# A change to a kernel

A Trainium2 kernel in Tile. Each change is traced through the code before it is run; then its result is given, and at the end why.

## The inputs

From the reference program:

~~~python
D_MODEL = 1024
BATCH = 1
SEQ = 256
DEPTH = 2
GRID_W = 64
CTX_LEN = 256
N_EVEN = (DEPTH + 1) // 2
N_ODD = DEPTH // 2
RMS_EPS = 1e-6
HEAD_DIM = 64
CONV_CH = D_MODEL // 2
CONV_K = 3
ATT_Q_HEADS = (D_MODEL // 2) // HEAD_DIM
ATT_KV_HEADS = ATT_Q_HEADS // 4
ATT_GROUP = ATT_Q_HEADS // ATT_KV_HEADS
ATT_Q_DIM = ATT_Q_HEADS * HEAD_DIM
ATT_KV_DIM = ATT_KV_HEADS * HEAD_DIM
IN_SPLITS = (CONV_CH, 2 * CONV_CH, 3 * CONV_CH, 3 * CONV_CH + ATT_Q_DIM, 3 * CONV_CH + ATT_Q_DIM + ATT_KV_DIM)
IN_PROJ_DIM = 3 * CONV_CH + ATT_Q_DIM + 2 * ATT_KV_DIM
Q_BLOCK = 128
ATT_SCALE = HEAD_DIM ** -0.5
ROPE_THETA = 10000.0
ROPE_AXIS_DIM = HEAD_DIM // 2
RWKV_HEAD = 64
RWKV_HEADS = D_MODEL // RWKV_HEAD
DECAY_LORA = 64
ICLR_LORA = 64
GATE_LORA = 128
GN_EPS = 64e-5
L2_EPS = 1e-12
PEER_HEADS = 8
PEER_NKEYS = 128
PEER_EXPERTS = PEER_NKEYS * PEER_NKEYS
PEER_TOPK = 16
PEER_QDIM = 256
PEER_HALF = PEER_QDIM // 2
PEER_CHUNK = 128
~~~

The reference program's inputs, by name, type and shape:

~~~text
x: float32 [1, 256, 1024]
c: float32 [1, 1024]
ctx: float32 [1, 256, 1024]
c_ctx: float32 [1024]
ada_w: float32 [2, 1024, 6144]
ada_b: float32 [2, 6144]
norm1_g: float32 [2, 1024]
norm2_g: float32 [2, 1024]
ev_w_in: float32 [1, 1024, 2304]
ev_conv_w: float32 [1, 3, 512]
ev_q_gain: float32 [1, 64]
ev_k_gain: float32 [1, 64]
ev_w_out: float32 [1, 1024, 1024]
od_mu: float32 [1, 6, 1024]
od_w_r: float32 [1, 1024, 1024]
od_w_k: float32 [1, 1024, 1024]
od_w_v: float32 [1, 1024, 1024]
od_w_o: float32 [1, 1024, 1024]
od_g1: float32 [1, 1024, 128]
od_g2: float32 [1, 128, 1024]
od_k_k: float32 [1, 1024]
od_k_a: float32 [1, 1024]
od_r_k: float32 [1, 16, 64]
od_w0: float32 [1, 2, 1024]
od_w1: float32 [1, 2, 1024, 64]
od_w2: float32 [1, 2, 64, 1024]
od_a0: float32 [1, 2, 1024]
od_a1: float32 [1, 2, 1024, 64]
od_a2: float32 [1, 2, 64, 1024]
od_gn_w: float32 [1, 1024]
od_gn_b: float32 [1, 1024]
peer_wq: float32 [2, 1024, 2048]
peer_keys: float32 [2, 8, 2, 128, 128]
peer_u: float32 [2, 16384, 1024]
peer_v: float32 [2, 16384, 1024]
~~~

## The kernel

This version passes the check below. Parts that the changes do not touch are left out, as marked.

~~~python
import numpy as np
from contextlib import ExitStack
import concourse.bass as bass
import concourse.tile as tile
from concourse import mybir
F32 = mybir.dt.float32
F32R = mybir.dt.float32r
F16 = mybir.dt.float16
F8 = mybir.dt.float8e4
U32 = mybir.dt.uint32
AF = mybir.ActivationFunctionType
ALU = mybir.AluOpType
AX = mybir.AxisListType
PSUM = bass.MemoryType.PSUM
D = 1024
# ... lines 16 to 18 left out
def make_consts():
# ... lines 20 to 28 left out
    tok = np.arange(256)
    inv = (np.float32(10000.0) ** (-np.arange(0, 32, 2, dtype=np.float32) / np.float32(32))).astype(np.float32)
    row, col = (tok // 64).astype(np.float32), (tok % 64).astype(np.float32)
# ... lines 32 to 50 left out
    where, at = {}, 0
# ... lines 52 to 58 left out
class TopK:
    def __init__(self, k, pool, name):
        self.k, self.pl, self.name = k, pool, name
# ... lines 62 to 64 left out
    def keys(self, hd, b, sc):
        V = self.k.V
        for c in range(2):
            M, X = self.M[:, b, 2 * hd + c], self.X[:, b, 2 * hd + c]
            s2 = self.pl.tile([128, 128], F32, name="s2", bufs=2)
            V.max(M[:, 0:8], sc[:, c])
            V.max_index(X[:, 0:8], M[:, 0:8], sc[:, c])
            V.match_replace(s2, M[:, 0:8], sc[:, c], -3e38)
            V.max(M[:, 8:16], s2)
            V.max_index(X[:, 8:16], M[:, 8:16], s2)
    def pair(self, q):
        k = self.k
        V = k.V
        def tile(shape, dt, name):
            return self.pl.tile([128] + shape, dt, name=name)
# ... lines 80 to 123 left out
            p1 = tile([16, 16, 4], F16, "pr")
# ... lines 125 to 140 left out
        g2 = tile([16, 16, 4], F16, "ge")
# ... lines 142 to 150 left out
    def finish(self, it):
        k = self.k
        for b in range(2):
# ... lines 154 to 158 left out
            k.Y.dma_start(it[:, :, 128 * b:128 * b + 128], iT)
R2 = [slice(0, 64), slice(64, 128)]
def do(gen):
    while True:
        try:
            next(gen)
        except StopIteration as e:
            return e.value
# ... lines 167 to 188 stand in the diff
        self.dsel = k.cst[f"dsel{kn}"]
    def twin(self):
        other = object.__new__(type(self))
        other.__dict__.update(self.__dict__)
        return other
    def at(self, tag):
        return dict(tag=tag) if self.lean else {}
    def load(self, k0):
        k, st, kn, dr, pl, I = self.k, self.st, self.kn, self.dr, self.pl, self.k.I
        Y = k.Y
        self.k0 = k0
        ks, fs = slice(k0, k0 + kn), slice(128 * k0, 128 * (k0 + kn))
        tk = slice(256 * st, 256 * st + 256)
        self.kT = pl.tile([128, kn, 256], F32, name="kT")
        Y.dma_start(self.kT, dr["k"][:, ks, tk])
        if st:
            self.rT = pl.tile([128, kn, 256], F32, name="rT")
            Y.dma_start(self.rT, dr["r"][:, ks, tk])
        self.w2 = pl.tile([128, 128 * kn], F32, name="w2")
        self.a2 = pl.tile([128, 128 * kn], F32, name="a2")
        Y.dma_start(self.w2, I["od_w2"][0].rearrange("d l n -> (d l) n")[:, fs])
        Y.dma_start(self.a2, I["od_a2"][0].rearrange("d l n -> (d l) n")[:, fs])
    def keys(self):
        k, kn, pl, k0 = self.k, self.kn, self.pl, self.k0
        V, S, P, T = k.V, k.S, k.P, k.T
        self.kk = pl.tile([128, kn, 256], F32, name="kk")
        sq = pl.tile([128, 2 * kn, 256], F32, name="sq", tag="lvw") if self.lean else pl.tile([128, kn, 256], F32, name="sq", tag="th")
        for j in range(kn):
            S.activation(self.kk[:, j], self.kT[:, j], AF.Copy, scale=self.cols["k_k"][:, k0 + j:k0 + j + 1])
            S.activation(sq[:, j], self.kk[:, j], AF.Square)
        yield
        p = k.mm()
        for j in range(kn):
            for b in range(2):
                o = 2 * (kn * b + j)
                T.matmul(p[:, o:o + 2], lhsT=sq[:, j, 128 * b:128 * b + 128], rhs=k.cst["half"], start=True, stop=True)
        n = 4 * kn
        rs = pl.tile([128, 2, n], F32, name="rs")
        V.tensor_scalar(rs[:, 0], p[:, 0:n], L2_EPS, None, op0=ALU.add)
        P.tensor_tensor(rs[:, 1], rs[:, 0], k.mhalf[:, :n], ALU.pow)
        rw = pl.tile([128, 2, kn, 2, 64], F32, name="rw", tag="tmp" if self.lean else "cum")
        S.activation(rw.rearrange("p b k h j -> p (b k h) j"), rs[:, 1, :, None].to_broadcast([128, n, 64]), AF.Copy, scale=0.5)
        yield
        yield
        p = k.mm()
        for j in range(kn):
            for b in range(2):
                T.transpose(p[:, 256 * j + 128 * b:256 * j + 128 * b + 128], rw[:, b, j].rearrange("p h j -> p (h j)"), k.ident)
        kkf = self.kk.rearrange("p k n -> p (k n)")
        V.tensor_mul(kkf, kkf, p[:, :256 * kn])
# ... lines 239 to 252 stand in the diff
    def prep_all(self, d):
        k, st, kn, nz, A, pl = self.k, self.st, self.kn, self.nz, self.A, self.pl
# ... lines 255 to 262 stand in the diff
            th, ta = tha[:, 0], tha[:, 1]
        else:
            th = pl.tile([128, kn, 256], F32, name="th")
            ta = pl.tile([128, kn, 256], F32, name="ta")
        for j in range(kn):
            p = k.mm()
            f = slice(128 * j, 128 * j + 128)
            r, dd = (R2[d], 0) if self.lean else (slice(0, 128), d)
            T.matmul(p[:, 0:256], lhsT=self.w2[r, f], rhs=self.lwa[r, dd, 0], start=True, stop=True)
            T.matmul(p[:, 256:512], lhsT=self.a2[r, f], rhs=self.lwa[r, dd, 1], start=True, stop=True)
            ck = slice(k0 + j, k0 + j + 1)
            S.activation(th[:, j], p[:, 0:256], AF.Tanh, bias=cols["w0"][:, d, ck], scale=0.5)
            S.activation(ta[:, j], p[:, 256:512], AF.Tanh, bias=cols["a0"][:, d, ck], scale=0.5)
        thf = th.rearrange("p k n -> p (k n)")
        V.tensor_scalar(thf, thf, 1.0, None, op0=ALU.add)
        if self.lean:
            ck = pl.tile([128, 2, kn, 256], F32, name="ck", tag="lvw")
# ... lines 280 to 291 left out
        px = pl.tile([128, kn, 4, 64], F32, name="pdx", tag="tmp" if self.lean else "th").rearrange("p k c t -> p (k c) t")
# ... lines 293 to 299 left out
        self.px[d] = px
# ... lines 301 to 306 left out
        S.activation(cf, cf, AF.Exp, scale=0.5 * KAPPA)
        bk = pl.tile([128, kn, 4, 2, 64], F32, name="bk")
# ... lines 309 to 314 left out
        V.scalar_tensor_tensor(ta, ta, 1.0, self.kk, op0=ALU.add, op1=ALU.mult)
        V.tensor_mul(b8[:, :, 0], ta.rearrange("p k (c t) -> p (k c) t", t=64), c8)
        self.ks[d], self.bk[d] = kd, bk
    def prep_z(self, d):
        k8 = self.kk.rearrange("p k (c t) -> p (k c) t", t=64)
        px = self.px[d]
        self.z_set(d, 0, lambda z, r: self.k.V.scalar_tensor_tensor(z, k8[r], -2.0, px[r], op0=ALU.mult, op1=ALU.mult))
# ... lines 322 to 327 left out
    def blocks(self, d):
        k, st, kn, nz, A, pl = self.k, self.st, self.kn, self.nz, self.A, self.pl
        V, S, P, T = k.V, k.S, k.P, k.T
        U = self.units
        b8 = self.bk[d].rearrange("p k c m s -> p (k c) m s")
        AM = self.AM[d] = A.tile([128, 2, kn, 4, nz, 64], F32, name=f"AM{d}")
# ... lines 334 to 347 left out
        tok = self.tok[d] = A.tile([128, kn, 4, 128], F32, name=f"tok{d}")
# ... lines 349 to 355 left out
        for hh in range(2):
# ... lines 357 to 359 left out
    def bonus_sum(self):
        k, kn = self.k, self.kn
        ks = self.ks
        k.P.tensor_tensor(ks[0], ks[0], ks[1], ALU.add)
        p = k.mm()
        for j in range(kn):
            ck = slice(self.k0 + j, self.k0 + j + 1)
            k.V.scalar_tensor_tensor(ks[0][:, j], self.rT[:, j], self.cols["r_k"][:, ck], ks[0][:, j], op0=ALU.mult, op1=ALU.mult)
            for c in range(4):
                for r in R2:
                    k.T.matmul(p[r, kn * c + j:kn * c + j + 1], lhsT=ks[0][r, j, 64 * c:64 * c + 64], rhs=k.ones[r, 0:1],
                               start=True, stop=True)
        self.bonus = self.A.tile([128, 4, kn], F32, name="bonus")
        k.V.tensor_copy(self.bonus.rearrange("p c k -> p (c k)"), p[:, 0:4 * kn])
    def solve_begin(self):
        k, U = self.k, self.U
        V = k.V
        X = self.X = U.tile([128, 16, 2, 16], F32, name="X", tag="X0")
        V.transpose(X.rearrange("p t b s -> p (t b s)"), self.Ac.rearrange("p t u -> p (t u)"))
        L = self.L = U.tile([128, 16, 2, 16], F32, name="L", tag="X1")
        V.tensor_scalar(L, X, self.dsel[:, 0:1], None, op0=ALU.mult)
        for b in range(2):
            V.scalar_tensor_tensor(L[:, :, b], X[:, :, b].rearrange("p t s -> p s t"), self.dsel[:, 1:2], L[:, :, b],
                                   op0=ALU.mult, op1=ALU.add)
# ... lines 384 to 390 stand in the diff
    def solve_end(self):
        V, TT = self.k.V, self.TT
        self.X0 = self.U.tile([128, 16, 32], F32, name="X0", tag="X0")
        self.X1 = self.U.tile([128, 16, 32], F32, name="X1", tag="X1")
        V.transpose(self.X0.rearrange("p t (b c) -> p t b c", b=2), TT.rearrange("p b c t -> p t b c"))
        V.transpose(self.X1.rearrange("p t (b c) -> p t b c", b=2), TT.rearrange("p b c t -> p c b t"))
    def levels(self, d):
        k, U = self.k, self.units
# ... lines 399 to 405 stand in the diff
                            k.cst["blk"][:, None, :, None].to_broadcast(sh), ALU.mult)
        az = self.AM[d].rearrange("p h k c a t -> p h (k c) a t")
        def prod(lhs, rhs):
            p = k.mm()
            for u in range(U):
                for r in R2:
# ... lines 412 to 418 stand in the diff
            return x
        x = coupling(0)
# ... lines 421 to 427 stand in the diff
                yield
            yield
            n = 16 << lv
            def half(a, late):
                a = a.rearrange("p u (q e n) -> p u q e n", e=2, n=n)
                return a[:, :, :, 1 if late else 0]
            for dst, lhs, rhs, late in ((r16, w, r16, d == 0), (t16, r16, w, d == 1))[:2 - lv]:
                o = half(dst, late)
                V.tensor_add(o, o, half(prod(lhs, rhs), late))
            yield
    def rows(self, hh):
        return R2[hh]
    def tri(self, d, hh, j, c, a):
        return self.AM[d][:, hh, j, c, a]
    def zop(self, d, hh, j, c, a):
        return self.z[d][R2[hh], j, c, a]
# ... lines 444 to 455 stand in the diff
        heads = [(d, j, hh, R2[hh]) for d in range(2) for j in range(kn) for hh in range(2)]
        def at(p, d, j, r):
            o = 64 * (kn * d + j)
            return p[r, o:o + 64]
        def f4(p):
            return p[:, :N].rearrange("p (d k n) -> p d k n", d=2, k=kn)
        def tile(name):
            return pl.tile([128, 2, kn, 64], F32, name=name, bufs=2 if name == "state" else None)
        rhs = self.ps()
        for d, j, hh, r in heads:
            T.matmul(at(rhs, d, j, r), lhsT=self.tri(d, hh, j, cs[d], 0), rhs=self.UV[d][:, cs[d], j, hh],
                     start=d + j == 0, stop=S0 is None and d + j == kn)
        if S0 is not None:
            for d, j, hh, r in heads:
                T.matmul(at(rhs, d, j, r), lhsT=self.zop(d, hh, j, cs[d], 0), rhs=S0[self.rows(hh), d, j], start=False, stop=d + j == kn)
        rsb = self.right_side(f4(rhs))
        yield
        pu = self.ps()
        for d, j, hh, r in heads:
            T.matmul(at(pu, d, j, r), lhsT=self.rop(d, hh, 4 * j + cs[d]), rhs=rsb(d, hh, j), start=True, stop=True)
        for d in range(2):
            for hh in range(2):
                e = S.copy if hh == 0 else V.tensor_copy
                e(self.UV[d][R2[0], cs[d], :, hh], pu[R2[hh], 64 * kn * d:64 * kn * (d + 1)].rearrange("p (k n) -> p k n", k=kn))
        yield
        Sn = None
        if not last:
            pS = self.ps()
            for d, j, hh, r in heads:
                T.matmul(at(pS, d, j, r), lhsT=self.tok[d][:, j, cs[d], 64 * hh:64 * hh + 64], rhs=self.UV[d][:, cs[d], j, hh],
# ... lines 486 to 488 left out
            if S0 is not None:
                ts = Sn if self.lean else tile("ts")
                V.tensor_add(ts, S0, src)
                src = ts
# ... lines 493 to 499 stand in the diff
            for d, j, hh, r in heads:
                T.matmul(at(py, d, j, r), lhsT=self.tri(d, hh, j, cs[d], 1), rhs=self.UV[d][:, cs[d], j, hh], start=False, stop=d + j == kn)
# ... lines 502 to 505 left out
            else:
                V.tensor_add(yi, yi, f4(py))
# ... lines 508 to 514 stand in the diff
        sh4 = [128, 4, kn, 64]
        vh = pl.tile([128, 4, kn, 64], F32, name="vh", bufs=1)
        for hh in range(2):
            for j in range(kn):
                f = 128 * (self.k0 + j) + 64 * hh
                Y.dma_start(vh[R2[hh], :, j], self.dr["v"][:, 4:8, f:f + 64])
        gw = pl.tile([128, 2, kn, 64], F32, name="gnw", bufs=1)
        for i, nm in enumerate(("od_gn_w", "od_gn_b")):
            src = I[nm]
            for hh in range(2):
                Y.dma_start(gw[R2[hh], i], bass.AP(tensor=src.tensor, offset=src.offset + 128 * self.k0 + 64 * hh,
# ... lines 526 to 545 left out
        for c in range(4):
            for j in range(kn):
                for r in R2:
                    T.matmul(pv[r, j, c], lhsT=yc4[r, c, j], rhs=k.ident[r, r], start=True, stop=True)
        o = pl.tile([128, kn, 256], F32, name="yo", tag="tmp", bufs=1)
# ... lines 551 to 574 stand in the diff
            op(z[R2[hh], :, a, hh], R2[hh])
    def rows(self, hh):
        return slice(0, 128)
    def tri(self, d, hh, j, c, a):
        return self.AM[d][:, j, c, a, hh]
    def zop(self, d, hh, j, c, a):
        return self.z[d][:, j, c, a, hh]
    def rop(self, d, hh, u):
        return self.R[d][:, u, hh]
    def right_side(self, p):
        t = self.padded(2)
        for hh in range(2):
            (self.k.S.copy if hh == 0 else self.k.V.tensor_copy)(t[R2[hh], :, hh], p[R2[hh]].rearrange("p d k n -> p (d k) n"))
        return lambda d, hh, j: t[:, self.kn * d + j, hh]
    def blocks(self, d):
        k, st, kn, nz, A, pl = self.k, self.st, self.kn, self.nz, self.A, self.pl
        V, S, P, T = k.V, k.S, k.P, k.T
        U = self.units
        b8 = self.bk[d].rearrange("p k c m s -> p (k c) m s")
        z = self.z[d].rearrange("p k c a h t -> p (k c) a h t")
        AM = self.AM[d] = A.tile([128, kn, 4, nz, 2, 64], F32, name=f"AM{d}")
        n = 128 * nz
        per = min(512 // n, U)
        af = AM.rearrange("p k c a h t -> p (k c) (a h t)")
        zf = z.rearrange("p u a h t -> p u (a h t)")
        for q in range(U // per):
            p = k.mm()
            pv = p[:, :per * n].rearrange("p (u n) -> p u n", n=n)
# ... lines 603 to 608 stand in the diff
            p = k.mm()
# ... lines 610 to 615 stand in the diff
                            k.cst["blk"][R2[0], None, :, None].to_broadcast([64, U, 4, 16]), ALU.mult)
        V.tensor_reduce(self.Ac[:, :, U * d:U * d + U], tmp.rearrange("p u b t -> p t u b"), axis=AX.X, op=ALU.add)
    def levels(self, d):
        k, U = self.k, self.units
        V, S, P, T = k.V, k.S, k.P, k.T
        r16 = self.R[d] = self.Rz[d]
        t16 = self.padded(1)
        for dst, src, e in ((r16, (self.X0, self.X1)[d], V), (t16, (self.X1, self.X0)[d], P)):
            for hh in range(2):
                sh = [64, U, 4, 16]
                e.tensor_tensor(dst[R2[hh], :, hh].rearrange("p k (b t) -> p k b t", b=4),
                                src[R2[hh], :, U * d:U * d + U].rearrange("p t k -> p k t")[:, :, None, :].to_broadcast(sh),
                                k.cst["blk"][R2[hh], None, :, None].to_broadcast(sh), ALU.mult)
        az = self.AM[d].rearrange("p k c a h t -> p (k c) a h t")
        def prod(lhs, rhs):
            out = []
            for q in range(U // 4):
# ... lines 633 to 636 left out
                out.append(p)
            return out
        def coupling(lv):
            x = self.padded(0)
            for hh in range(2):
                P.tensor_tensor(x[R2[hh], :, hh], az[R2[0], :, 0, hh], k.cst[f"lm{lv + 1}"][R2[0], None, :].to_broadcast([64, U, 64]), ALU.mult)
            return x
        x = coupling(0)
# ... lines 645 to 651 stand in the diff
                x = coupling(1)
# ... lines 653 to 655 left out
            def half(a, late):
                a = a.rearrange("p u (q e n) -> p u q e n", e=2, n=n)
                return a[:, :, :, 1 if late else 0]
            for dst, lhs, rhs, late in ((r16, w, r16, d == 0), (t16, r16, w, d == 1))[:2 - lv]:
                for q, p in enumerate(prod(lhs, rhs)):
                    o = half(dst[:, 4 * q:4 * q + 4].rearrange("p u h n -> p u (h n)"), late)
                    V.tensor_add(o, o, half(p.rearrange("p (u n) -> p u n", u=4), late))
            yield
class K:
    def __init__(self, ctx, tc, I, out, dump=None, stop=None):
        self.ctx, self.tc, self.nc = ctx, tc, tc.nc
        self.I, self.out = I, out
        self._dump = dump or (lambda n, ap: None)
        self.stop = stop
        nc = tc.nc
        self.V, self.S, self.P, self.T, self.Y = nc.vector, nc.scalar, nc.gpsimd, nc.tensor, nc.sync
        self.c = ctx.enter_context(tc.tile_pool(name="consts", bufs=1, reuse_waits="tile"))
        self.dp = ctx.enter_context(tc.tile_pool(name="dram", bufs=1, space=bass.MemoryType.DRAM))
# ... lines 674 to 685 left out
        V, c = self.V, self.c
# ... lines 687 to 692 left out
        return self.ps.tile(list(shape), F32, name=name, tag="mm")
    def acc(self, shape=(128, 512), name="acc"):
        return self.ps.tile(list(shape), F32, name=name, tag="acc")
# ... lines 696 to 700 left out
        self.T.matmul(out, lhsT=ah, rhs=bh, start=start, stop=False)
        self.T.matmul(out, lhsT=al, rhs=bh, start=False, stop=False)
        self.T.matmul(out, lhsT=ah, rhs=bl, start=False, stop=stop)
    def strip(self, pool, w, c0, n=256, perm=False, lean=False, le=None, nh=2):
        nr, nh = (1, 1) if lean else (self.nraw, nh)
        wd = n if lean else 256
        raw = pool.tile([128, 8, wd], F32, name="wraw", bufs=nr)
# ... lines 708 to 717 left out
    def strips(self, pool, specs, ahead=1, **kw):
        q, left = [], list(specs)
# ... lines 720 to 734 left out
    def silu_c(self, pool):
        I = self.I
# ... lines 737 to 745 left out
        self.sc = self.c.tile([128, 8, 4], F32R, name="silu")
# ... lines 747 to 752 left out
    def ada(self, pool, wpool, layer, lean=False, grow=("grow", 1)):
        V, T, S, Y = self.V, self.T, self.S, self.Y
# ... lines 755 to 778 left out
        for ch in range(6):
            perm = ch in (3, 4)
            R = pool.tile([5, D], F32, name="adarow")
# ... lines 782 to 813 left out
        self.Y.dma_start(g, bass.AP(tensor=src.tensor, offset=src.offset, ap=[[0, 128], [1, n]]))
        return g
    def norm_T(self, pool, x, AB, n, st, dst, perm, tag="n_xr"):
# ... lines 817 to 829 left out
        for tp in range(4):
# ... lines 831 to 844 left out
    def layer0(self, hD, xD, iD):
        I, tc, V, S, P, T, Y = self.I, self.tc, self.V, self.S, self.P, self.T, self.Y
        self.nraw = 3
        with ExitStack() as e0, ExitStack() as e1, ExitStack() as e2, ExitStack() as e3:
# ... lines 849 to 1013 left out
            xs = self.norm_split(pn, 0, hs[0], 1, xD[0])
# ... lines 1015 to 1019 left out
            with tc.tile_pool(name="m0s", bufs=3, reuse_waits="tile") as ws:
                self.score(ws, pn, 0, xs, kS, iD[0])
    def pool(self, es, name, bufs, side="left"):
        return es.enter_context(self.tc.tile_pool(name=name, bufs=bufs, reuse_waits="tile", side=side))
# ... lines 1024 to 1037 left out
    def keys_T(self, pl, layer):
        kS = pl.tile([128, 16, 128], F32, name="keysT")
        keys = pl.tile([128, 16, 128], F32, name="keys")
        self.Y.dma_start(keys, self.I["peer_keys"][layer].rearrange("h p k d -> k (h p) d"))
        for q in range(4):
            p = self.mm()
            for i in range(4):
                self.T.transpose(p[:, 128 * i:128 * i + 128], keys[:, 4 * q + i], self.ident)
            self.S.copy(kS[:, 4 * q:4 * q + 4], p.rearrange("p (i n) -> p i n", i=4))
        return kS
    def norm_split(self, pl, layer, h, st, xD):
        xT = pl.tile([128, 8, 256], F32, name="x2T")
        do(self.norm_T(pl, h, self.AB[layer], 1, st, xT, True))
        xs = [pl.tile([128, 8, 256], F32R, name=f"xs{i}") for i in range(2)]
        self.split(xs[0], xs[1], xT)
        self.Y.dma_start(xD, xT)
        self._dump(f"x2T{layer}{st}", xT)
        return xs
    def score(self, wp, pl, layer, xs, kS, iD):
        S, T = self.S, self.T
        tk = TopK(self, pl, f"{layer}")
        ws = self.strips(wp, [(self.I["peer_wq"][layer], 256 * hd) for hd in range(8)], ahead=2, perm=True, nh=3)
        for hd in range(8):
            wh, wl = next(ws)
            p = self.mm()
            for c in range(2):
                for k in range(8):
                    s = slice(128 * c, 128 * c + 128)
                    self.mm3(p[:, 256 * c:256 * c + 256], (wh[:, k, s], wl[:, k, s]), (xs[0][:, k], xs[1][:, k]), k == 0, k == 7)
            qs = wp.tile([128, 2, 256], F32, name="qs")
            S.copy(qs.rearrange("p c n -> p (c n)"), p)
            p = self.acc()
            pv = p.rearrange("p (a c k) -> p a c k", a=2, c=2)
            for a in range(2):
                for c in range(2):
                    T.matmul(pv[:, a, c], lhsT=qs[:, c, 128 * a:128 * a + 128], rhs=kS[:, 2 * hd + c], start=True, stop=True)
            sc = wp.tile([128, 2, 2, 128], F32, name="sc")
            S.copy(sc, pv)
            for a in range(2):
                tk.keys(hd, a, sc[:, a])
            if hd % 2:
                do(tk.pair(hd // 2))
        tk.finish(iD)
    def select_shadow(self, layer, st, hd, xD, iD):
        I, tc, S, T, Y = self.I, self.tc, self.S, self.T, self.Y
        sD = [self.dp.tile([128, 16, 128], F32, name=f"sD{i}") for i in range(2)]
        kD = self.dp.tile([128, 16, 128], F32, name="kD")
        with tc.tile_pool(name="shx", bufs=1, reuse_waits="tile") as px:
            xs = [px.tile([128, 8, 256], F32R, name=f"xs{i}") for i in range(2)]
            with tc.tile_pool(name="shn", bufs=1, reuse_waits="tile") as pn:
# ... lines 1088 to 1098 left out
            with tc.tile_pool(name="shw", bufs=1, reuse_waits="tile") as pw:
                for q in range(4):
                    keys = pw.tile([128, 4, 128], F32, name="keys")
# ... lines 1102 to 1108 left out
                    for hh in range(2):
# ... lines 1110 to 1125 left out
                        sc = pw.tile([128, 2, 2, 128], F32, name="sc")
# ... lines 1127 to 1130 left out
        with tc.tile_pool(name="sht", bufs=1, reuse_waits="tile") as pool:
            tk = TopK(self, pool, f"{layer}s")
            for hd_ in range(8):
                for b in range(2):
                    sc = pool.tile([128, 2, 128], F32, name="scl", bufs=3)
# ... lines 1136 to 1143 left out
    def rwkv_cols(self):
        I, V = self.I, self.V
        cols = self.cols = {}
        with self.tc.tile_pool(name="r2c", bufs=1, reuse_waits="tile") as cp:
            r = cp.tile([104, 128], F32, name="r2row")
            for nm, o, n in (("od_k_k", 0, 8), ("od_k_a", 8, 8), ("od_r_k", 16, 8), ("od_w0", 24, 16), ("od_a0", 40, 16),
                             ("od_mu", 56, 48)):
                src = I[nm]
# ... lines 1152 to 1160 left out
        V.tensor_scalar(ka[:, 0], cc[:, 8:16], 0.5, None, op0=ALU.mult)
        V.tensor_scalar(ka[:, 1], cc[:, 8:16], -0.5, 1.0, op0=ALU.mult, op1=ALU.add)
# ... lines 1163 to 1169 stand in the diff
        ts = slice(t0, t0 + 256)
        nb = 1 if lean else 2
# ... lines 1172 to 1187 stand in the diff
                if st == 0:
                    if k < 4:
# ... lines 1190 to 1194 left out
                elif k < 4:
# ... lines 1196 to 1202 left out
                elif k < 6:
# ... lines 1204 to 1209 left out
            if not lean:
                xx = px.tile([128, 8, 256], F32, name="xx")
                for k in range(8):
                    shift(k)
            def mix(m, out):
# ... lines 1215 to 1222 stand in the diff
                        yield
            ng = 1024 // n
            left = []
# ... lines 1226 to 1232 stand in the diff
                        o += w.shape[1]
                    raws.append((raw, o))
            def strip(le=V):
                raw, m = raws.pop(0)
                wh = wp.tile([128, 8, n], F32R, name="wh", bufs=nb)
                wl = wp.tile([128, 8, n], F32R, name="wl", bufs=nb)
                self.split(wh[:, :, :m], wl[:, :, :m], raw[:, :, :m], le)
                load()
# ... lines 1241 to 1251 stand in the diff
                yield
                x = []
                yield from mix(m, x)
# ... lines 1255 to 1261 left out
                Y.dma_start(dr[name][:, ts], o)
                yield
            def feat(m, name):
                x = []
                yield from mix(m, x)
                for g in range(ng):
                    wh, wl = strip(P if g % 2 else V)
                    yield
                    for c in range(n // 128):
                        p = self.mm()
                        s = slice(128 * c, 128 * c + 128)
                        for k in range(8):
                            self.mm3(p[:, :256], (wh[:, k, s], wl[:, k, s]), x[k], k == 0, k == 7)
# ... lines 1275 to 1284 stand in the diff
                wh, wl = strip(P if g % 2 else V)
                yield
                if lean:
# ... lines 1288 to 1293 left out
                for tb in range(2):
                    p = self.mm()
                    s = slice(128 * tb, 128 * tb + 128)
                    if lean:
# ... lines 1298 to 1301 left out
                    o = pl.tile([128, 256], F32, name="xm" if lean else "pout")
                    S.copy(o[:, :n], p[:, :n])
                    for cp in range(2):
# ... lines 1305 to 1311 stand in the diff
        yield from self.rwkv_project(0, hd, dr, lean)
        with tc.tile_pool(name="sU", bufs=1, reuse_waits="tile") as U, tc.tile_pool(name="sA", bufs=1, reuse_waits="tile") as A, tc.tile_pool(name="sP", bufs=1, reuse_waits="tile") as tp:
            sc = Scan(self, 0, 1, dr, A, tp, U, lean=True)
            def front(g):
                sc.load(g)
                yield
                yield from sc.keys()
                yield
                sc.prep_all(0)
            yield from front(0)
            for g in range(8):
                yield
                sc.start()
                sc.prep_z(0)
                yield
                sc.blocks(0)
# ... lines 1328 to 1339 left out
                sc.solve_end()
                for d in range(2):
                    yield from sc.levels(d)
                cur = sc.twin()
                nxt = front(g + 1) if g < 7 else iter(())
                Sd = None
                for i in range(4):
                    it = cur.step(i, Sd)
                    while True:
                        try:
                            next(it)
                        except StopIteration as e:
                            Sd = e.value
                            break
                        next(nxt, None)
                        yield
# ... lines 1356 to 1425 stand in the diff
                V.tensor_mul(y[:, k], y[:, k], p[:, :256])
            yh = pl.tile([128, 8, 256], F32R, name="yh")
# ... lines 1428 to 1439 stand in the diff
        NT = 128 * NP
        with ExitStack() as es:
            pl = es.enter_context(tc.tile_pool(name="pp", bufs=2, reuse_waits="tile"))
# ... lines 1443 to 1445 left out
            def begin(n):
                layer, st, xd, itd, hd, last = passes[n]
                it = pl.tile([128, 3, 256], F32, name="it", tag="oh")
                Y.dma_start(it, itd)
                i16 = pl.tile([128, 2, 256], F16, name="i16", bufs=1)
                V.tensor_copy(i16, it[:, 0:2])
                V.tensor_scalar(it[:, 2], it[:, 2], 32768.0, None, op0=ALU.mult)
                g16 = pl.tile([128, 2, 256], F16, name="g16", bufs=1)
                V.tensor_copy(g16[:, 0], it[:, 2])
                V.tensor_sub(g16[:, 1], it[:, 2], g16[:, 0])
# ... lines 1456 to 1465 left out
            def gen(gq, j):
# ... lines 1467 to 1474 left out
                A = [pl.tile([128, 32, 16], F16, name=f"A{i}", bufs=1) for i in range(2)]
# ... lines 1476 to 1547 left out
            def finish(n):
                layer, st, xd, itd, hd, last = passes[n]
# ... lines 1550 to 1606 left out
    def run(self):
        tc, I = self.tc, self.I
        dp = self.dp
        hD = [dp.tile([128, 2, D], F32, name=f"hD{i}") for i in range(2)]
        xD = [dp.tile([128, 8, 256], F32, name=f"xD{i}") for i in range(2)]
        iD = [dp.tile([128, 3, 256], F32, name=f"iD{i}") for i in range(2)]
# ... lines 1613 to 1616 left out
        dr, sS, yD = self.mixer1_tensors()
        def ada1():
            with tc.tile_pool(name="a1w", bufs=1, reuse_waits="tile") as wp, tc.tile_pool(name="ada1", bufs=1, reuse_waits="tile") as ap:
# ... lines 1620 to 1648 left out
def kernel(**inputs):
# ... lines 1650 to 1652 left out
    arrays, I = {}, {}
    for name in _INS + ['consts']:
        a = CONSTS if name == 'consts' else np.ascontiguousarray(inputs[name])
        arrays[f"in_{name}_dram"] = a
        I[name] = nc.dram_tensor(f"in_{name}_dram", a.shape, mybir.dt.from_np(a.dtype), kind="ExternalInput").ap()
# ... lines 1658 to 1663 left out
~~~

## The check

Each version is built for the chip and then run in the instruction-level simulator with its race detector on. The run must end, and the outputs must be finite and agree with the reference within bounds. A version can fail by a data race, a semaphore race, a deadlock, NaN or inf, wrong values, a read of memory that it has not written, or a refusal by the build. The simulator fills memory that was never written with NaN and refuses most reads of bytes that still belong to an earlier tile. Tile gives a tile its slot at its first write; tiles of one tag take their slots in the order in which the code first writes them, while other ready work may be reordered; a deadlock over slots is found when the kernel is built.

## Change 1, to the kernel above

~~~diff
--- before.py
+++ after.py
@@ -167,22 +167,19 @@
 class Scan:
     def __init__(self, k, st, kn, dr, A, pl, U, lean=False):
         self.k, self.st, self.kn, self.cols, self.dr = k, st, kn, k.cols, dr
-        self.A, self.pl, self.U, self.lean = A, pl, U, lean
+        self.A, self.pl, self.ql, self.U, self.lean = A, pl, pl, U, lean
         self.ps = k.mm if lean else k.acc
         self.nz = 1 + st
         self.units = 4 * kn
         V = k.V
         ss = slice(256 * st, 256 * st + 256)
-        self.lwa = U.tile([128, 1 if lean else 2, 2, 256], F32, name="lwa")
+        self.lwa = pl.tile([128, 1 if lean else 2, 2, 256], F32, name="lwa", bufs=1) if not lean else U.tile([128, 1, 2, 256], F32, name="lwa")
         for d in range(2):
             if not lean:
                 V.memset(self.lwa[R2[1 - d], d], 0.0)
             for i, nm in enumerate(("lw", "la")):
                 k.Y.dma_start(self.lwa[R2[d], 0 if lean else d, i], dr[nm][R2[d], ss])
         self.alloc()
-        if not lean:
-            self.Ac = U.tile([128, 16, 32], F32, name="Ac")
-            V.memset(self.Ac, 0.0)
         self.TT = U.tile([128, 2, 16, 16], F32, name="TT")
         V.memset(self.TT, 0.0)
         V.memset(self.TT.rearrange("p g c t -> p g (c t)")[:, :, ::17], 1.0)
@@ -239,14 +236,10 @@
     def start(self):
         k, st, kn, k0, dr, A = self.k, self.st, self.kn, self.k0, self.dr, self.A
         fs = slice(128 * k0, 128 * (k0 + kn))
-        self.UV = [A.tile([128, 4, kn, 2, 64], F32, name=f"UV{d}") for d in range(2)]
+        self.UV = [(A if self.lean else self.ql).tile([128, 4, kn, 2, 64], F32, name=f"UV{d}", bufs=1) for d in range(2)]
         for d in range(2):
             k.P.memset(self.UV[d][R2[0]], 0.0)
             k.Y.dma_start(self.UV[d][R2[1]].rearrange("p c k h i -> p c (k h i)"), dr["v"][:, 4 * st:4 * st + 4, fs])
-        if self.lean:
-            self.Ac = self.U.tile([128, 16, 32], F32, name="Ac", tag="X1")
-            self.k.V.memset(self.Ac, 0.0)
-        self.AM, self.tok, self.R = [None] * 2, [None] * 2, [None] * 2
     def prep(self, d):
         self.prep_all(d)
         self.prep_z(d)
@@ -255,8 +248,11 @@
         V, S, P, T = k.V, k.S, k.P, k.T
         k0, cols, U = self.k0, self.cols, self.units
         if d == 0:
-            self.PC = A.tile([128, 4, 2, kn], F32, name="PC", bufs=2)
+            self.PC = A.tile([128, 4, 2, kn], F32, name="PC", bufs=2 if self.lean else 1)
             self.operands()
+            self.AM, self.tok, self.R = [None] * 2, [None] * 2, [None] * 2
+            self.Ac = self.U.tile([128, 16, 32], F32, name="Ac", tag="X1")
+            V.memset(self.Ac, 0.0)
             self.ks, self.bk, self.px = [None] * 2, [None] * 2, [None] * 2
         if self.lean:
             tha = pl.tile([128, 2, kn, 256], F32, name="tha", tag="th")
@@ -384,7 +380,7 @@
     def solve_rows(self, t0, t1):
         V, TT, L = self.k.V, self.TT, self.L
         for t in range(t0, t1):
-            pr = (self.pl if self.lean else self.U).tile([128, 2, 15 * 15], F32, name="prod", tag="bk" if self.lean else "prod")
+            pr = self.pl.tile([128, 2, 15 * 15], F32, name="prod", tag="bk" if self.lean else "prod")
             pv = pr[:, :, :t * t].rearrange("p g (c s) -> p g c s", c=t)
             V.tensor_tensor(pv, TT[:, :, 0:t, 0:t], L[:, t, :, None, 0:t].to_broadcast([128, 2, t, t]), ALU.mult)
             V.tensor_reduce(TT[:, :, 0:t, t], pv, axis=AX.X, op=ALU.add)
@@ -399,7 +395,7 @@
         V, S, P, T = k.V, k.S, k.P, k.T
         sh = [128, U, 4, 16]
         r16 = self.R[d] = self.A.tile([128, U, 64], F32, name=f"R{d}")
-        t16 = self.pl.tile([128, U, 64], F32, name="t16", **self.at("th"))
+        t16 = self.ql.tile([128, U, 64], F32, name="t16", **self.at("th"))
         for dst, src, e in ((r16, (self.X0, self.X1)[d], V), (t16, (self.X1, self.X0)[d], V if self.lean else P)):
             e.tensor_tensor(dst.rearrange("p k (b t) -> p k b t", b=4),
                             src[:, :, U * d:U * d + U].rearrange("p t k -> p k t")[:, :, None, :].to_broadcast(sh),
@@ -412,7 +408,7 @@
                     T.matmul(p[r, 64 * u:64 * u + 64], lhsT=lhs[r, u], rhs=rhs[r, u], start=True, stop=True)
             return p[:, :64 * U].rearrange("p (u n) -> p u n", n=64)
         def coupling(lv):
-            x = self.pl.tile([128, U, 64], F32, name="xz", **self.at("bk"))
+            x = self.ql.tile([128, U, 64], F32, name="xz", **self.at("bk"))
             for hh in range(2):
                 e = V if self.lean and hh else P
                 e.tensor_tensor(x[R2[hh]], az[R2[0], hh, :, 0], k.cst[f"lm{lv + 1}"][R2[0], None, :].to_broadcast([64, U, 64]), ALU.mult)
@@ -421,7 +417,7 @@
         for _ in range(4 - d):
             yield
         for lv in range(2):
-            w = self.pl.tile([128, U, 64], F32, name="lvw", bufs=1, tag="lvw")
+            w = self.ql.tile([128, U, 64], F32, name="lvw", bufs=1, tag="lvw")
             S.copy(w, prod(x, t16))
             if lv == 0:
                 x = coupling(1)
@@ -444,12 +440,12 @@
     def rop(self, d, hh, u):
         return self.R[d][R2[hh], u]
     def right_side(self, p):
-        t = self.pl.tile([128, 2, self.kn, 64], F32, name="rsb")
+        t = self.ql.tile([128, 2, self.kn, 64], F32, name="rsb")
         self.k.S.copy(t[:, 0], p[:, 0])
         self.k.V.tensor_copy(t[:, 1], p[:, 1])
         return lambda d, hh, j: t[R2[hh], d, j]
     def step(self, i, S0, last=False):
-        k, st, kn, pl = self.k, self.st, self.kn, self.pl
+        k, st, kn, pl = self.k, self.st, self.kn, self.ql
         V, S, T = k.V, k.S, k.T
         cs = (i, 3 - i)
         N = 128 * kn
@@ -493,7 +489,7 @@
             V.tensor_tensor(Sn, src, self.PC[:, i, :, :, None].to_broadcast([128, 2, kn, 64]), ALU.mult)
         if st:
             if i == 0:
-                self.y = self.A.tile([128, 4, kn, 64], F32, name="y", bufs=1)
+                self.y = pl.tile([128, 4, kn, 64], F32, name="y", bufs=1)
             py = self.ps()
             for d, j, hh, r in heads:
                 T.matmul(at(py, d, j, r), lhsT=self.zop(d, hh, j, cs[d], 1), rhs=S0[self.rows(hh), d, j], start=d + j == 0, stop=False)
@@ -508,7 +504,7 @@
         yield
         return Sn
     def readout(self, yD):
-        k, kn, pl, U, I = self.k, self.kn, self.pl, self.units, self.k.I
+        k, kn, pl, U, I = self.k, self.kn, self.ql, self.units, self.k.I
         V, S, P, T, Y = k.V, k.S, k.P, k.T, k.Y
         y8 = self.y.rearrange("p c k n -> p (c k) n")
         sh = [128, U, 64]
@@ -551,24 +547,28 @@
         S.copy(o, p[:, :256 * kn].rearrange("p (k n) -> p k n", k=kn))
         Y.dma_start(yD[:, self.k0:self.k0 + kn], o)
 class ScanPad(Scan):
+    def zeros(self, t):
+        for hh in range(2):
+            self.k.P.memset(t[R2[hh], :, 1 - hh], 0.0)
+        return t
+    def parity(self, pool):
+        self.As.append((pool, [pool.tile([128, self.kn, 4, self.nz, 2, 64], F32, name=f"zr{d}") for d in range(2)]))
+        for t in self.As[-1][1]:
+            self.zeros(t.rearrange("p k c a h t -> p (k c a) h t"))
     def alloc(self):
-        U, kn = self.U, self.kn
+        self.As = []
+    def late(self, pool):
         pad = [128, self.units, 2, 64]
-        self.zr = [[U.tile([128, kn, 4, self.nz, 2, 64], F32, name=f"zr{b}{d}") for d in range(2)] for b in range(2)]
-        self.Rz = [U.tile(pad, F32, name=f"Rz{d}") for d in range(2)]
-        self.xz = [U.tile(pad, F32, name=f"xz{b}") for b in range(2)]
-        self.wz = [U.tile(pad, F32, name="wz")]
-        self.rz = [U.tile([128, 2 * kn, 2, 64], F32, name=f"rz{b}") for b in range(2)]
-        self.turn = [0, 0, 0]
-        for t in [t.rearrange("p k c a h t -> p (k c a) h t") for row in self.zr for t in row] + self.xz + self.wz + self.Rz + self.rz:
-            for hh in range(2):
-                self.k.P.memset(t[R2[hh], :, 1 - hh], 0.0)
+        return dict(ql=pool, Rz=[self.zeros(pool.tile(pad, F32, name=f"Rz{d}", bufs=1)) for d in range(2)],
+                    sets=[[self.zeros(pool.tile([128, n, 2, 64], F32, name=f"{nm}{i}", bufs=1)) for i in range(nb)]
+                          for nm, n, nb in (("xz", self.units, 1), ("wz", self.units, 1), ("rz", 2 * self.kn, 2))],
+                    turn=[0, 0, 0])
     def padded(self, i):
-        ts = (self.xz, self.wz, self.rz)[i]
+        ts = self.sets[i]
         self.turn[i] += 1
         return ts[self.turn[i] % len(ts)]
     def operands(self):
-        self.z = self.zr[(self.k0 // self.kn) % 2]
+        pass
     def z_set(self, d, a, op):
         z = self.z[d].rearrange("p k c a h t -> p (k c) a h t")
         for hh in range(2):
@@ -603,6 +603,7 @@
             for u in range(per):
                 T.matmul(pv[:, u], lhsT=b8[:, q * per + u].rearrange("p m s -> p (m s)"), rhs=zf[:, q * per + u], start=True, stop=True)
             V.tensor_tensor(af[:, q * per:q * per + per], pv, k.cst[f"mask{d}"][:, None, :n].to_broadcast([128, per, n]), ALU.mult)
+            yield
         tok = self.tok[d] = A.tile([128, kn, 4, 128], F32, name=f"tok{d}")
         tf = tok.rearrange("p k c j -> p (k c j)")
         for q in range(U // 4):
@@ -610,6 +611,7 @@
             for u in range(4):
                 T.transpose(p[:, 128 * u:128 * u + 128], b8[:, 4 * q + u].rearrange("p m s -> p (m s)"), k.ident)
             (S.copy if q == 0 else V.tensor_copy)(tf[:, 512 * q:512 * q + 512], p)
+            yield
         tmp = pl.tile([128, U, 4, 16], F32, name="tmp", bufs=1)
         for hh in range(2):
             P.tensor_tensor(tmp[R2[hh]], AM.rearrange("p k c a h (b t) -> p (k c) a h b t", b=4)[R2[0], :, 0, hh],
@@ -645,7 +647,7 @@
         for _ in range(4 - d):
             yield
         for lv in range(2):
-            w = self.pl.tile([128, U, 2, 64], F32, name="lvw", bufs=1, tag="lvw")
+            w = self.ql.tile([128, U, 2, 64], F32, name="lvw", bufs=1, tag="lvw")
             for q, p in enumerate(prod(x, t16)):
                 S.copy(w[:, 4 * q:4 * q + 4].rearrange("p u h n -> p (u h n)"), p)
             if lv == 0:
@@ -1163,7 +1165,7 @@
         cols["ka"] = ka
         self.ones = self.c.tile([128, 1], F32, name="ones")
         V.memset(self.ones, 1.0)
-    def rwkv_project(self, st, hd, dr, lean=False):
+    def rwkv_project(self, st, hd, dr, lean=False, side="left"):
         I, tc, V, S, P, T, Y = self.I, self.tc, self.V, self.S, self.P, self.T, self.Y
         mu, AB = self.cols["mu"], self.AB[1]
         t0 = 256 * st
@@ -1172,16 +1174,16 @@
         n = 128 if lean else 256
         self.nraw = 3
         with ExitStack() as es:
-            px = es.enter_context(tc.tile_pool(name="r1x", bufs=1, reuse_waits="tile"))
+            px = self.pool(es, "r1x", 1, side)
             xT = px.tile([128, 8, 256], F32, name="xT1")
-            with tc.tile_pool(name="r1n", bufs=1, reuse_waits="tile") as np_:
+            with tc.tile_pool(name="r1n", bufs=1, reuse_waits="tile", side=side) as np_:
                 h = np_.tile([128, 2, D], F32, name="h1")
                 Y.dma_start(h, hd)
                 yield from self.norm_T(np_, h, AB, 0, 1 - st, xT, False)
             yield
             self._dump(f"xT1{st}", xT)
-            wp = es.enter_context(tc.tile_pool(name="r1w", bufs=2, reuse_waits="tile"))
-            pl = es.enter_context(tc.tile_pool(name="r1", bufs=nb))
+            wp = self.pool(es, "r1w", 2, side)
+            pl = self.pool(es, "r1", nb, side)
             def shift(k):
                 x, e = xT[:, k], (P if k % 2 else V)
                 o = pl.tile([128, 256], F32, name="xx") if lean else xx[:, k]
@@ -1215,8 +1217,8 @@
                 for k in range(8):
                     x = pl.tile([128, 256], F32, name="xm")
                     V.scalar_tensor_tensor(x, shift(k) if lean else xx[:, k], mu[:, m, k:k + 1], xT[:, k], op0=ALU.mult, op1=ALU.add)
-                    h = pl.tile([128, 256], F32R, name="xmh", bufs=8 * nb)
-                    l = pl.tile([128, 256], F32R, name="xml", bufs=8 * nb)
+                    h = pl.tile([128, 256], F32R, name="xmh", bufs=8 if lean else 12)
+                    l = pl.tile([128, 256], F32R, name="xml", bufs=8 if lean else 12)
                     self.split(h, l, x, P if k % 2 else V)
                     out.append((h, l))
                     if k % 2:
@@ -1226,7 +1228,7 @@
             def load():
                 if left:
                     src = left.pop(0)
-                    raw = wp.tile([128, 8, n], F32, name="wraw", bufs=1 if lean else 4)
+                    raw = wp.tile([128, 8, n], F32, name="wraw", bufs=1 if lean else 2)
                     o = 0
                     for w in src:
                         Y.dma_start(raw[:, :, o:o + w.shape[1]], w.rearrange("(k p) n -> p k n", p=128))
@@ -1241,11 +1243,11 @@
                 return wh, wl
             raws = []
             left += [[I["od_w1"][0, 0], I["od_w1"][0, 1]], [I["od_a1"][0, 0], I["od_a1"][0, 1]]]
-            for w in ("od_w_k", "od_w_v") + (("od_w_r",) if st else ()):
+            for w in ("od_w_k", "od_w_r", "od_w_v") if st else ("od_w_k", "od_w_v"):
                 left += [[I[w][0][:, n * g:n * g + n]] for g in range(ng)]
             if st:
                 left.append([I["od_g1"][0]])
-            for _ in range(1 if lean else 3):
+            for _ in range(1 if lean else 2):
                 load()
             def lora(m, func, name):
                 wh, wl = strip()
@@ -1275,10 +1277,12 @@
                         o = pl.tile([128, 256], F32, name="pout")
                         S.copy(o, p[:, :256])
                         Y.dma_start(dr[name][:, n // 128 * g + c, ts], o)
-                    yield
+                    yield name
             yield from lora(1, AF.Tanh, "lw")
             yield from lora(4, AF.Copy, "la")
             yield from feat(2, "k")
+            if st:
+                yield from feat(0, "r")
             x = []
             yield from mix(3, x)
             for g in range(ng):
@@ -1305,7 +1309,6 @@
                         Y.dma_start(dr["v"][:, 4 * st + 2 * tb + cp, n * g:n * g + n], o[R2[cp], :n])
                 yield
             if st:
-                yield from feat(0, "r")
                 yield from lora(5, AF.Sigmoid, "lg")
     def rwkv_ctx(self, hd, dr, sS, lean=True):
         tc = self.tc
@@ -1356,70 +1359,88 @@
                 for _ in nxt:
                     yield
                 self.Y.dma_start(sS[:, :, g:g + 1], Sd)
-    def rwkv_latent(self, dr, sS, yD):
-        tc = self.tc
-        kn = 2
-        with tc.tile_pool(name="sU", bufs=1, reuse_waits="tile") as U, tc.tile_pool(name="sA", bufs=2, reuse_waits="tile") as A, tc.tile_pool(name="sP", bufs=2, reuse_waits="tile") as tp:
-            sc = [ScanPad(self, 1, kn, dr, A, tp, U)]
-            sc.append(sc[0].twin())
-            ng = 8 // kn
-            sc[0].load(0)
-            do(sc[0].keys())
-            for g in range(-1, ng):
-                a, b = sc[g % 2] if g >= 0 else None, sc[(g + 1) % 2] if g + 1 < ng else None
-                if a:
-                    Sd = tp.tile([128, 2, kn, 64], F32, name="Sin")
-                    self.Y.dma_start(Sd, sS[:, :, kn * g:kn * g + kn])
-                if b:
-                    b.start()
-                for d in range(2):
-                    if b:
-                        b.prep(d)
-                    if a:
-                        do(a.levels(d))
-                for i in range(4):
-                    if a:
-                        Sd = do(a.step(i, Sd, i == 3))
-                    if b and i < 2:
-                        b.blocks(i)
-                        if i == 1:
-                            b.bonus_sum()
-                            b.solve_begin()
-                            b.solve_rows(1, 4)
-                    elif b:
-                        b.solve_rows((4, 11)[i - 2], (11, 16)[i - 2])
-                    if i == 1 and g + 2 < ng:
-                        nxt = sc[g % 2].twin()
-                        nxt.load(kn * (g + 2))
-                        do(nxt.keys())
-                if b:
-                    b.solve_end()
-                if a:
-                    self._dump(f"y{g}", a.y)
-                    a.readout(yD)
-                if g + 2 < ng:
-                    sc[g % 2] = nxt
     def mixer1_tensors(self):
         dp = self.dp
         dr = {n: dp.tile(s, F32, name="d_" + n) for n, s in
               dict(lw=[128, 512], la=[128, 512], lg=[128, 512], k=[128, 8, 512], r=[128, 8, 512], v=[64, 8, 1024]).items()}
         return dr, dp.tile([128, 2, 8, 64], F32, name="d_S"), dp.tile([128, 8, 256], F32, name="d_y")
-    def mixer1(self, hd, dr, sS, yD, xD=None, iD=None):
-        I, tc, V, T = self.I, self.tc, self.V, self.T
-        do(self.rwkv_project(1, hd, dr))
-        self.rwkv_latent(dr, sS, yD)
+    def mixer1(self, hd, dr, sS, yD, xD, iD):
+        I, tc, V, S, T, Y = self.I, self.tc, self.V, self.S, self.T, self.Y
+        kn, ng = 2, 4
+        with ExitStack() as e0, ExitStack() as e1, ExitStack() as e2, ExitStack() as e3:
+            U = self.pool(e0, "sU", 1)
+            A0 = self.pool(e1, "sA0", 1, "right")
+            tp = self.pool(e2, "sP", 2, "right")
+            pj = self.rwkv_project(1, hd, dr, side="right")
+            while next(pj) != "r":
+                pass
+            sc = ScanPad(self, 1, kn, dr, None, tp, U)
+            sc.parity(A0)
+            def prepare(g):
+                c = sc.twin()
+                c.A, c.z = c.As[g % 2]
+                c.load(kn * g)
+                yield c
+                yield from c.keys()
+                for d in range(2):
+                    c.prep_all(d)
+                    yield
+                    c.prep_z(d)
+                    yield
+                for d in range(2):
+                    yield from c.blocks(d)
+                c.bonus_sum()
+                c.solve_begin()
+                yield
+                for t in range(1, 16):
+                    c.solve_rows(t, t + 1)
+                    yield
+                c.solve_end()
+            def solve(g, c):
+                Sd = c.ql.tile([128, 2, kn, 64], F32, name="Sin")
+                Y.dma_start(Sd, sS[:, :, kn * g:kn * g + kn])
+                c.start()
+                for d in range(2):
+                    yield from c.levels(d)
+                for i in range(4):
+                    Sd = yield from c.step(i, Sd, i == 3)
+                self._dump(f"y{g}", c.y)
+                c.readout(yD)
+            def merge(main, side):
+                alive = [main, side]
+                while alive:
+                    for it in list(alive):
+                        if next(it, alive) is alive:
+                            alive.remove(it)
+            pre = prepare(0)
+            cur = next(pre)
+            merge(pj, pre)
+            late = self.pool(e3, "sL", 1)
+            sc.parity(late)
+            more = sc.late(late)
+            for g in range(ng):
+                cur.__dict__.update(more)
+                pre = prepare(g + 1) if g + 1 < ng else iter(())
+                nxt = next(pre, None)
+                if nxt is None:
+                    e2.close()
+                    e1.close()
+                merge(solve(g, cur), pre)
+                cur = nxt
+            e3.close()
+            e0.close()
         with ExitStack() as es:
             pl = self.pool(es, "r3", 1)
             ew = es.enter_context(ExitStack())
             wp = self.pool(ew, "r3w", 2)
             h = pl.tile([128, 2, D], F32, name="h3")
-            self.Y.dma_start(h, hd)
+            Y.dma_start(h, hd)
             y = pl.tile([128, 8, 256], F32, name="y3")
-            self.Y.dma_start(y, yD)
+            Y.dma_start(y, yD)
             lg = pl.tile([128, 256], F32, name="lg3")
-            self.Y.dma_start(lg, dr["lg"][:, 256:])
+            Y.dma_start(lg, dr["lg"][:, 256:])
             g2 = pl.tile([128, D], F32, name="g2")
-            self.Y.dma_start(g2, I["od_g2"][0])
+            Y.dma_start(g2, I["od_g2"][0])
             for k in range(8):
                 p = self.mm()
                 T.matmul(p[:, :256], lhsT=g2[:, 128 * k:128 * k + 128], rhs=lg, start=True, stop=True)
@@ -1428,12 +1449,11 @@
             yl = pl.tile([128, 8, 256], F32R, name="yl")
             self.split(yh, yl, y)
             self.out_proj(wp, pl, I["od_w_o"][0], yh, yl, (1, 0), h)
-            self.Y.dma_start(hd, h)
-            if xD is not None:
-                kS = self.keys_T(pl, 1)
-                xs = self.norm_split(pl, 1, h, 0, xD)
-                ew.close()
-                self.score(self.pool(ew, "r3s", 3), pl, 1, xs, kS, iD)
+            Y.dma_start(hd, h)
+            kS = self.keys_T(pl, 1)
+            xs = self.norm_split(pl, 1, h, 0, xD)
+            ew.close()
+            self.score(self.pool(ew, "r3s", 3), pl, 1, xs, kS, iD)
     def peer_passes(self, passes, shadow=None):
         I, tc, V, S, P, T, Y = self.I, self.tc, self.V, self.S, self.P, self.T, self.Y
         NP = len(passes)
~~~

### Trace

1. The hunks, in order.
 - `Scan.__init__`: adds `ql`, moves non-lean `lwa` to `pl`, drops the one-time `Ac`.
 - `start`: `UV` comes from `ql`; the `Ac`, `AM`, `tok`, `R` setup leaves.
 - `prep_all(0)`: takes that setup; `Ac` uses tag `X1` of `U`; `PC` has one buffer when not lean.
 - `solve_rows`: the non-lean `prod` moves from `U` to `pl`, under its own tag `prod`.
 - `levels`, `right_side`, `step`, `readout`: allocate from `ql`.
 - `ScanPad`: `parity` makes z sets per pool, `late` makes `Rz`, `xz`, `wz`, `rz`; `xz` falls to one tile; `blocks` becomes a generator.
 - `rwkv_project`: right side, `xmh`/`xml` 12 slots, `wraw` 2, order k, r, v.
 - `mixer1`: `prepare`, `solve` and `merge` replace `rwkv_latent`.

2. Is `Ac` ready under its name in every caller? `ScanPad` reaches `prep_all(0)` in `prepare`, before `blocks` and `solve_begin`. In the lean path `front` calls `sc.prep_all(0)`, while `cur = sc.twin()` runs its steps. The assignments replace lists on `sc` only; `cur` holds the old `AM`, `tok`, `R`. The lean `start()` follows `front` and no longer resets them. `V.memset(self.Ac, 0.0)` covers columns 16 to 31, which the padded reduce (U = 8, columns 0–7 and 8–15) never writes. Both paths have their bytes.

3. Tags `X0`, `X1` in `U`, one slot each. In one group: `Ac` (X1), `X` (X0, transposed from `Ac`), `L` (X1, made from `X`), then `X0` and `X1`. `L` needs `Ac` released; its last reader is the transpose into `X`, already past. The final `X0` needs `X` released, after `L` was built; the final `X1` needs `L` released, after row 15. No circle inside a group.

4. Across groups: can the `Ac` of g+1 be written in code before `levels(1)` of g reads `X1`? Yes: `keys` has three yields, while `levels(0)` alone starts with four. The memset therefore waits for a release that later code supplies. Does that later code depend on the memset? `levels(1)` needs `Rz`, `wz` and mm banks. The mm tiles of g+1 that come earlier are among those of `keys`, `prep_all`, the mask products and the token transposes; each is drained by instructions that do not touch `Ac`. Only `V.tensor_reduce(self.Ac...)`, the second `tmp` and the solve wait. Other ready work may pass the waiting memset, so the wait resolves.

5. `prod` has its own tag `prod`, two slots in `tp`; `bk[0]` and `bk[1]` hold the two `bk` slots for `blocks`. Row 1 is written after `blocks` of both directions, so both can be free. The next group's `bk` follows row 15. `prod` is 450 floats against 1024 for `bk`, but it does not share that slot: its tag adds two slots of its own to `tp`.

6. One `xz` tile: `x = coupling(0)`, then `prod(x, t16)` reads it and only then `x = coupling(1)` overwrites it. The order against the tensor reads is a tracked hazard on one tile. `wz` is reused at `levels(1)`, after the `levels(0)` products. Operand zeros: `zeros` clears `t[R2[hh], :, 1 - hh]`, and users write `[R2[hh], :, hh]`; together they cover all partitions and both halves. `rz` keeps two. These tiles survive all four groups because they are held in `more`.

7. Parity: g = 0 and 2 use `A0`, 1 and 3 use `late`. `As` is one list shared by twins, so the `prepare(1)` body finds `As[1]`, appended before the loop. `prepare(2)` writes `A0` while `solve(1)` reads `late`; `solve(0)` finished within its own `merge`, including `readout`, which reads `bonus`. `PC`, `AM`, `tok`, `bonus` with one slot per parity suffice. `cur.__dict__.update(more)` comes before `solve` is advanced, so `start` takes `UV` from `late`. `prepare` itself calls neither `padded` nor `ql`.

8. Early start of the scan: `while next(pj) != "r"` stops after the first r strip, which writes `n // 128 * g + c` = 0 and 1. `load(0)` reads `r` features 0:2, exactly these, and `k` is complete. `lw` and `la` are written before `ScanPad` loads `lwa`. `v` is read only in `start` and `readout`, after `merge(pj, pre)` has drained `pj`. Groups 1–3 load later still. DRAM tiles order the transfers by their waits; the Trainium skill's DMA page warns that the queue alone would not, but nothing here leans on queue order.

9. Projection buffers: a mix holds 8 pairs; with 12 slots the next mix takes 4 and then waits for earlier readers, all earlier in code. `wraw`: two preloads, and `strip` splits the popped tile before `load()` asks for a slot. The list order k, r, v, g1 equals consumption.

10. Pool lifetimes: right stack `A0`, `tp`, then the projection pools, which close when `pj` ends. At g = 3 `next(pre, None)` gives None, and `e2` then `e1` close. `solve(3)` has A = `late`, uses `ql`, `U` and constants; printed lines show no `tp` read there. Left closes `late`, then `U`.

11. PSUM: do interleaved generators hold a bank over a yield? `blocks` consumes `p` before its new yields; `step` evacuates `rhs` and `pu` before yielding; `levels` copies both `prod` tiles at once. Accumulating matmuls of `step` stay in their own acc tile, so a neighbour's start flag hits another bank; the skill's PSUM page forbids two open groups that both start in the same bank × quadrant.

12. Single slots in `late`: `Sin`, `ts`, `lvw`, `y` have one live instance each and `state` keeps `bufs=2`. Part of `readout`'s allocations is left out, so its tags cannot be counted. Space: z, `AM` and `tok` come to about 40 KiB per parity and `late` adds about 40 to 50 KiB; `tp` and constants are partly hidden, so no total forms. The cuts to 12 and 2 buffers work the other way.

13. Weighing: the riskiest new access is `Ac` of g+1 on `X1` while `levels(1)` of g still has to read that slot; the release by all readers, and the absence of a dependence back, close it. Space and hidden readout tags remain the residual risk, by a build refusal or slot deadlock. The forecast is that the version passes.

Verdict before the run: it passes the check (chance of passing: 77 in 100).

### Result

The version passed the check.

## Why change 1 passed

A near version produced NaN or inf:

~~~text
NonfiniteError: d_r_3882 has 65536 nan elements, 100%
~~~

From that version to this one:

~~~diff
--- before.py
+++ after.py
@@ -1278,10 +1278,9 @@
                         S.copy(o, p[:, :256])
                         Y.dma_start(dr[name][:, n // 128 * g + c, ts], o)
-                    yield
+                    yield name
             yield from lora(1, AF.Tanh, "lw")
             yield from lora(4, AF.Copy, "la")
             yield from feat(2, "k")
             if st:
-                yield "k"
                 yield from feat(0, "r")
             x = []
@@ -1374,5 +1373,5 @@
             tp = self.pool(e2, "sP", 2, "right")
             pj = self.rwkv_project(1, hd, dr, side="right")
-            while next(pj) != "k":
+            while next(pj) != "r":
                 pass
             sc = ScanPad(self, 1, kn, dr, None, tp, U)
~~~

The easiest place to break was the start of the scan before the projection ends. `pre = prepare(0)` and `cur = next(pre)` run `load(0)`, which copies `dr["r"][:, ks, tk]` with `ks` 0 to 1. The DMA that fills those features must be written earlier in code, because Tile orders a read only behind writes already traced. The near run bears this out.

`while next(pj) != "r"` together with `yield name` in `feat` provides it. The first "r" comes after strip g = 0, whose two stores write features `n // 128 * g + c` = 0 and 1. `k` is complete by then, and later groups load only after `merge(pj, pre)` has drained `pj`.

The near version stopped at `yield "k"`, placed before `yield from feat(0, "r")`. No store into `d_r` had been traced, so `load(0)` read unwritten DRAM. The message counts 65536 NaN elements, 100%: exactly 128 × 2 × 256, the slice that `rT` takes, and not the 128 × 8 × 512 = 524288 elements of the whole tensor. On a chip that read would return whatever the DRAM held (not run).

The trace in hindsight. Step 8 decided it: it named the stop after the first r strip, features 0 and 1, and the matching `load(0)`; the near version has that load but lacks the stop after the r strip. Recounted: `prod` 450 floats against 1024 for `bk`; z, `AM` and `tok` 16 + 16 + 8 = 40 KiB per parity.

Step 13 ranked the `Ac` wait on `X1` as the riskiest access; the near run points to the `r` read instead. The pass settles the open doubts about space and slot deadlock for the build. Steps 10, 11 and 12 rested partly on left-out lines of `readout` and `step`; step 4 relied on other ready work passing the waiting memset.

To carry over. When a consumer generator is started before its producer generator has ended, check that the yield it stops on comes after the stores of exactly the slice the first load reads.
